# A change to a kernel

A Trainium2 kernel in Tile for eight cores. Each change is traced through the code before it is run; then its result is given, and at the end why.

## The inputs

From the reference program:

~~~python
D_MODEL = 1024
BATCH = 1
SEQ = 2048
DEPTH = 1
N_MEM = 256
RMS_EPS = 1e-6
RG_HEADS = 8
RG_HEAD_DIM = 64
RG_W = RG_HEADS * RG_HEAD_DIM
CONV_WIDTH = 4
LRU_C = 8.0
DA_HEADS = 4
DA_HEAD_DIM = 64
DA_V_DIM = 2 * DA_HEAD_DIM
DA_W = DA_HEADS * DA_V_DIM
LAYER_INDEX = 1
LAMBDA_INIT = 0.8 - 0.6 * math.exp(-0.3 * (LAYER_INDEX - 1))
Q_BLOCK = 128
XA_HEADS = 4
XA_HEAD_DIM = 128
XA_W = XA_HEADS * XA_HEAD_DIM
D_MIX = RG_W + DA_W + XA_W
IN_SPLITS = [RG_W, RG_W,
             DA_HEADS * 2 * DA_HEAD_DIM, DA_HEADS * 2 * DA_HEAD_DIM,
             DA_W, DA_W,
             XA_W, XA_W]
D_IN = sum(IN_SPLITS)
kernel_name = "hymba_style_rglru_diffattn_memxattn_layer"
_first_inputs = setup_float32
_narrow_inputs = setup_float32
~~~

The reference program's inputs, by name, type and shape, before any split over the cores:

~~~text
x: bfloat16 [1, 2048, 1024]
mem: bfloat16 [1, 256, 1024]
g_pre: bfloat16 [1024]
g_mem: bfloat16 [1024]
w_in: bfloat16 [1024, 4096]
w_mem_kv: bfloat16 [1024, 1024]
conv_w: bfloat16 [4, 512]
conv_b: bfloat16 [512]
w_rg_a: bfloat16 [8, 64, 64]
b_rg_a: bfloat16 [512]
w_rg_x: bfloat16 [8, 64, 64]
b_rg_x: bfloat16 [512]
lru_lambda: bfloat16 [512]
lambda_q1: bfloat16 [64]
lambda_k1: bfloat16 [64]
lambda_q2: bfloat16 [64]
lambda_k2: bfloat16 [64]
g_subln: bfloat16 [128]
w_out: bfloat16 [1536, 1024]
g_post: bfloat16 [1024]
~~~

## The kernel

This version passes the check below.

~~~python
import math
import ml_dtypes
import numpy as np
from concourse import bass, mybir
from concourse.replica_groups import get_cc_xor_peer_info
F32 = mybir.dt.float32
BF = mybir.dt.bfloat16
I32 = mybir.dt.int32
AF = mybir.ActivationFunctionType
OP = mybir.AluOpType
AX = mybir.AxisListType
ET = mybir.EngineType
POOL = ET.Pool
LAMBDA_INIT = 0.8 - 0.6 * math.exp(-0.3 * 0)
EPS = 1e-6
RGX, RGG, DQ, DK, DV, DG, XQ, XG = range(8)
SAFE_PROD = (8.0 * 60.0) ** 2
NEG = -1e30
def input_shard_spec():
    return {}
def kernel(tc, ins, outs):
    from contextlib import ExitStack
    nc = tc.nc
    out = outs[0]
    x, mem = ins["x"], ins["mem"]
    sp, act, dve, pe, pool = nc.sync, nc.scalar, nc.vector, nc.tensor, nc.gpsimd
    pid = nc.partition_id()
    h = pid // 2
    j = pid % 2
    ident_np = np.eye(128, dtype=np.float32)
    tri_np = np.triu(np.ones((128, 128), dtype=np.float32))
    neg_np = (1.0 - np.tril(np.ones((128, 128), dtype=np.float32))) * NEG
    cbf = nc.inline_tensor(np.concatenate([ident_np, tri_np, neg_np], axis=1).astype(ml_dtypes.bfloat16), name="cbf_tab")
    jt = np.zeros((8, 128, 4), dtype=np.float32)
    for r in range(8):
        jt[r, :, 0] = r % 2
        jt[r, :, 1] = 1 - r % 2
        jt[r, :, 2] = (1 - r % 2) * NEG
    jtab = nc.inline_tensor(jt, name="j_tab")
    with ExitStack() as es:
        big = es.enter_context(tc.sbuf_pool(name="big", bufs=1))
        wk = es.enter_context(tc.sbuf_pool(name="wk", bufs=2))
        def T(shape, dt, name):
            return big.tile(shape, dt, name=name)
        k_par = [T([128, 1024], BF, f"k_par{m}") for m in range(2)]
        v_par = T([128, 8, 130], BF, "v_par")
        tail_par = T([128, 8, 4], BF, "tail_par")
        carr = T([128, 2, 16], F32, "carr")
        kmax = T([128, 2, 2], F32, "kmax")
        yRA = T([128, 2, 4, 2, 128], BF, "yRA")
        yRD = [T([128, 4, 128], BF, f"yRD{c}") for c in range(2)]
        G = [T([128, 8, 1024], BF, f"G{c}") for c in range(2)]
        consts = T([128, 384], BF, "consts")
        ident, tri, negm = consts[:, 0:128], consts[:, 128:256], consts[:, 256:384]
        jv = T([128, 4], F32, "jv")
        w = T([128, 8, 8, 128], BF, "w")
        wkv = T([128, 8, 2, 128], BF, "wkv")
        wo = T([128, 12, 1024], BF, "wo")
        prow_g = T([16, 128], BF, "prow_g")
        prow = T([16, 128], BF, "prow")
        lamr = T([128, 4, 64], BF, "lamr")
        wga = T([128, 128], BF, "wga")
        wgx = T([128, 128], BF, "wgx")
        gpost = T([128, 1024], BF, "gpost")
        xres = T([128, 2, 1024], BF, "xres")
        early_cm = tc.sbuf_pool(name="early", bufs=1)
        early = early_cm.__enter__()
        xn = early.tile([128, 8, 1024], BF, name="xn")
        memn = T([128, 2, 1024], BF, "memn")
        xv = x[0].rearrange("(i j p) d -> p j i d", j=2, p=128)
        wv = ins["w_in"].rearrange("(k p) (g h f) -> p k h g f", p=128, g=8, h=4)
        def load_x(q):
            sp.dma_start(out=xn[:, 2 * q : 2 * q + 2, :], in_=xv[:, bass.ds(j, 1), 2 * q : 2 * q + 2, :].rearrange("p a i d -> p (a i) d"))
        def load_w(g):
            sp.dma_start(out=w[:, :, g, :], in_=wv[:, :, bass.ds(h, 1), g, :].rearrange("p k a f -> p k (a f)"))
        act.dma_start(out=consts[:], in_=cbf[:, :])
        act.dma_start(out=prow_g[0:8, :], in_=ins["g_pre"].rearrange("(k p) -> k p", p=128))
        act.dma_start(out=prow_g[8:16, :], in_=ins["g_mem"].rearrange("(k p) -> k p", p=128))
        wkvv = ins["w_mem_kv"].rearrange("(k p) (g h f) -> p k h g f", p=128, g=2, h=4)
        load_x(0)
        load_x(1)
        load_x(2)
        load_w(RGX)
        load_x(3)
        for g in (DK, DV, DQ):
            load_w(g)
        sp.dma_start(out=memn[:], in_=mem[0].rearrange("(b p) d -> p b d", p=128))
        for g in range(2):
            sp.dma_start(out=wkv[:, :, g, :], in_=wkvv[:, :, bass.ds(h, 1), g, :].rearrange("p k a f -> p k (a f)"))
        for g in (XQ, RGG, DG, XG):
            load_w(g)
        wov = ins["w_out"].rearrange("(k p) d -> p k d", p=128)
        xr = x[0].rearrange("(c h j p) d -> p c h j d", c=2, h=4, j=2)
        xr4 = x[0].rearrange("(t a j b p) d -> t p a j b d", t=4, a=2, j=2, b=2)
        def load_wo(k):
            pool.memset(wo[0:1, k, 0:1], 0.0)
            sp.dma_start(out=wo[:, k : k + 2, :], in_=wov[:, k : k + 2, :])
        def load_post():
            pool.memset(gpost[0:1, 0:1], 0.0)
            sp.dma_start(out=gpost[:], in_=ins["g_post"].rearrange("(a f) -> a f", a=1).broadcast_to([128, 1024]))
            sp.dma_start(out=xres[:, 0, :], in_=xr[:, 0, bass.ds(h, 1), bass.ds(j, 1), :].rearrange("p a b d -> p (a b d)"))
            for t in (2, 3):
                src = xr4[t, :, bass.ds(pid // 4, 1), bass.ds(j, 1), bass.ds(h % 2, 1), :].rearrange("p a j b d -> p (a j b d)")
                sp.dma_start(out=xres[64 * t - 128 : 64 * t - 64, 1, :], in_=src)
        pool.dma_start(out=jv[:], in_=jtab[bass.ds(pid, 1), :, :].rearrange("a p f -> (a p) f"))
        dve.memset(prow[:], 0.0)
        pool.dma_start(out=prow[0:4, :], in_=ins["conv_w"][:, bass.ds(h * 128, 128)])
        for n, nm in enumerate(["conv_b", "b_rg_a", "b_rg_x", "lru_lambda"]):
            pool.dma_start(out=prow[4 + n : 5 + n, :], in_=ins[nm].rearrange("(a f) -> a f", a=1)[:, bass.ds(h * 128, 128)])
        pool.dma_start(out=prow[8:9, :], in_=ins["g_subln"].rearrange("(a f) -> a f", a=1))
        dve.memset(wga[:], 0.0)
        dve.memset(wgx[:], 0.0)
        for t, nm in ((wga, "w_rg_a"), (wgx, "w_rg_x")):
            for e in range(2):
                pool.dma_start(out=t[64 * e : 64 * e + 64, 64 * e : 64 * e + 64], in_=ins[nm][bass.ds(h * 2 + e, 1), :, :].rearrange("a p f -> (a p) f"))
        for n, nm in enumerate(["lambda_q1", "lambda_k1", "lambda_q2", "lambda_k2"]):
            act.dma_start(out=lamr[:, n, :], in_=ins[nm].rearrange("(a f) -> a f", a=1).broadcast_to([128, 64]))
        eps_c = T([128, 1], F32, "eps_c")
        dve.memset(eps_c[:], EPS)
        c16 = T([128, 1], F32, "c16")
        dve.memset(c16[:], 0.0625)
        ind = T([128, 4], BF, "ind")
        dve.memset(ind[:], 0.0)
        dve.memset(ind[0:64, 0:1], 1.0)
        dve.memset(ind[64:128, 1:2], 1.0)
        dve.memset(ind[:, 2:3], 0.5 ** 0.5)
        ones3 = T([3, 1], BF, "ones3")
        dve.memset(ones3[:], 1.0)
        psS = es.enter_context(tc.psum_pool(name="psS", bufs=4))
        psO = es.enter_context(tc.psum_pool(name="psO", bufs=1))
        slots = {"n": 0, "all": True}
        def stile(dt=F32, n=512):
            slots["n"] += 1
            if slots["all"] and slots["n"] % 2:
                return psO.tile([128, n], dt, name="s_ps", tag=f"o{slots['n'] // 2 % 4}")
            return psS.tile([128, n], dt, name="s_ps", tag="s")
        hnT = T([128, 8, 1024], BF, "hnT")
        memT = T([128, 8, 256], BF, "memT")
        k_own = [T([128, 1024], BF, f"k_own{m}") for m in range(2)]
        v_own = T([128, 8, 130], BF, "v_own")
        tail_own = T([128, 8, 4], BF, "tail_own")
        qz = [T([128, 1024], BF, f"qz{m}") for m in range(2)]
        xqT = T([128, 1024], BF, "xqT")
        kmT = T([128, 256], BF, "kmT")
        vm = T([128, 2, 130], BF, "vm")
        sg = {g: T([128, 1024], BF, f"sg{g}") for g in (RGG, DG, XG)}
        rgx = T([128, 8, 132], BF, "rgx")
        yA = T([128, 2, 4, 2, 128], BF, "yA")
        yD = [T([128, 4, 128], BF, f"yD{c}") for c in range(2)]
        pool.memset(v_own[:, :, 128:130], 1.0)
        pool.memset(vm[:, :, 128:130], 1.0)
        for m in range(2):
            oh = slice(64 - 64 * m, 128 - 64 * m)
            for t in (k_own[m], k_par[m]):
                pool.memset(t[oh, :], 0.0)
                pool.memset(t[64 - 64 * m : 65 - 64 * m, :], 1.0)
            pool.memset(qz[m][oh, :], 0.0)
        ss = T([128, 16], F32, "ss")
        rst = T([128, 16], F32, "rst")
        pG = T([128, 16], F32, "pG")
        gpre, gmem = pG[:, 0:8], pG[:, 8:16]
        def blk(t, b0, n, f=128):
            return t.rearrange("p (b f) -> p b f", f=f)[:, b0 : b0 + n, :]
        def rsqrt_mean(o, s, n):
            act.activation(o, s, AF.Ln, scale=1.0 / n, bias=eps_c[:])
            act.activation(o, o, AF.Exp, scale=-0.5)
        def norm_stats(src, blks, base, late=False):
            hb = []
            for n, b in enumerate(blks):
                sq = wk.tile([128, 1024], BF, name="sqk", tag="sqk")
                col = ss[:, base + b : base + b + 1]
                if n % 2 and not late:
                    dve.scalar_tensor_tensor(sq[:], src[:, b, :], 1.0, src[:, b, :], OP.mult, OP.mult, accum_out=col)
                else:
                    act.activation(sq[:], src[:, b, :], AF.Square, accum_out=col)
                if n % 2:
                    rsqrt_mean(rst[:, base + b - 1 : base + b + 1], ss[:, base + b - 1 : base + b + 1], 1024)
                    for bb in (b - 1, b):
                        t = src[:, bb, :] if late else early.tile([128, 1024], BF, name="hn", tag="hn", bufs=4)
                        dve.tensor_scalar(t if late else t[:], src[:, bb, :], rst[:, base + bb : base + bb + 1], None, OP.mult)
                        hb.append(t)
            return hb
        def norm_tr(hb, dstT, g, col0, late=False):
            W = len(hb) * 128
            for dk in range(8):
                ps = stile(BF, 1024)
                for b, t in enumerate(hb):
                    pe.transpose(ps[:, b * 128 : b * 128 + 128], t[:, dk * 128 : dk * 128 + 128], ident)
                o = dstT[:, dk, col0 : col0 + W]
                if dk % 2 and not late:
                    act.activation(o, ps[:, 0:W], AF.Copy, scale=g[:, dk : dk + 1])
                else:
                    dve.tensor_scalar(o, ps[:, 0:W], g[:, dk : dk + 1], None, OP.mult)
        def projT(g, hf, tag=None):
            ps = psO.tile([128, 512], F32, name="g_ps", tag=tag) if tag else stile()
            for dk in range(8):
                pe.matmul(ps[:], w[:, dk, g, :], hnT[:, dk, hf * 512 : hf * 512 + 512], start=dk == 0, stop=dk == 7)
            return ps
        def gate_half(g, hf, ps=None):
            if ps is None or isinstance(ps, str):
                ps = projT(g, hf, ps)
            th = wk.tile([128, 512], BF, name="th", tag="th")
            act.activation(th[:], ps[:], AF.Tanh, scale=0.5)
            dve.scalar_tensor_tensor(sg[g][:, hf * 512 : hf * 512 + 512], th[:], 1.0, ps[:], OP.add, OP.mult)
        def gate(g):
            for hf in range(2):
                gate_half(g, hf)
        def proj_k(hf):
            cs = slice(hf * 512, hf * 512 + 512)
            ps = projT(DK, hf)
            act.copy(k_own[0][0:64, cs], ps[0:64, :])
            dve.tensor_copy(k_own[1][64:128, cs], ps[64:128, :])
        def proj_v(hf):
            ps = stile()
            for b in range(4):
                for dk in range(8):
                    pe.matmul(ps[:, b * 128 : b * 128 + 128], hnT[:, dk, (4 * hf + b) * 128 : (4 * hf + b) * 128 + 128], w[:, dk, DV, :], start=dk == 0, stop=dk == 7)
            dve.tensor_copy(v_own[:, 4 * hf : 4 * hf + 4, 0:128], blk(ps[:], 0, 4))
        def proj_x(hf):
            ps = projT(RGX, hf)
            act.copy(rgx[:, 4 * hf : 4 * hf + 4, 4:132], blk(ps[:], 0, 4))
            act.copy(tail_own[:, 4 * hf : 4 * hf + 4, :], blk(ps[:], 0, 4)[:, :, 124:128])
        es.enter_context(tc.manual_schedule())
        act.preload_act_table_set("natural_log_exp_and_others")
        pps = stile(BF, 1024)
        pe.transpose(pps[:, 0:16], prow_g[:], ident[0:16, 0:16])
        dve.tensor_copy(pG[:], pps[:, 0:16])
        hb = norm_stats(xn, (0, 1, 2, 3), 0)
        norm_tr(hb[0:2], hnT, gpre, 0)
        norm_tr(hb[2:4], hnT, gpre, 256)
        hb = norm_stats(xn, (4, 5, 6, 7), 0)
        proj_x(0)
        proj_k(0)
        norm_tr(hb[0:2], hnT, gpre, 512)
        norm_tr(hb[2:4], hnT, gpre, 768)
        early_cm.__exit__(None, None, None)
        rgp = es.enter_context(tc.sbuf_pool(name="rgp", bufs=1, reuse_waits="tile"))
        def R(shape, dt, name):
            return rgp.tile(shape, dt, name=name)
        proj_x(1)
        with tc.collective(
            replica_groups=[list(range(8))],
            shared_outs=[k_par[0][:], k_par[1][:], v_par[:], tail_par[:], carr[:], kmax[:], yRA[:], yRD[0][:], yRD[1][:], G[0][:], G[1][:]],
            sems=11,
        ) as cc:
            s_t, s_kv, s_c, s_a, s_y0, s_y1, s_y2, s_g0, s_g1, s_g2, s_g3 = cc.sems
            s_y = (s_y0, s_y1, s_y2)
            def arms():
                for arm in tc.SwitchCoreId([POOL], n=256):
                    def peer(x, arm=arm):
                        p = get_cc_xor_peer_info(arm.logical, x, node_id_4=arm.node_id_4)
                        return p, bin(p.peer_dma_mask).count("1")
                    yield arm, arm.logical % 8, peer
            def send(p, dst, src, sem):
                cc.remote_dma(dst, src, remote_sem=sem, pid=p.peer_pid, routing_id=p.peer_routing_id, dma_engine_mask=p.peer_dma_mask)
            for arm, me, peer in arms():
                p, n = peer(1)
                send(p, tail_par[:], tail_own[:], s_t)
                cc.wait_inc(s_t, n, acquire=[tail_par[:]])
            pT = T([128, 16], F32, "pT")
            pps = stile(BF, 1024)
            pe.transpose(pps[:, 0:16], prow[:], ident[0:16, 0:16])
            dve.tensor_copy(pT[:], pps[:, 0:16])
            cw = pT[:, 0:4]
            cb, ba, bx, lrl, gsub = (pT[:, 4 + n : 5 + n] for n in range(5))
            drv = T([128, 8], F32, "drv")
            ba2, bx2, m4sp, m512sp, gs4, lamn, m8sp = (drv[:, n : n + 1] for n in range(7))
            dve.tensor_scalar(ba2, ba, 0.5, None, OP.mult)
            dve.tensor_scalar(bx2, bx, 0.5, None, OP.mult)
            sp1 = T([128, 4], F32, "sp1")
            dve.tensor_scalar(sp1[:, 2:3], lrl, -1.0, 0.0, OP.mult, OP.max)
            dve.scalar_tensor_tensor(sp1[:, 0:1], sp1[:, 2:3], 2.0, lrl, OP.mult, OP.add)
            act.activation(sp1[:, 1:2], sp1[:, 0:1], AF.Exp, scale=-1.0)
            act.activation(sp1[:, 1:2], sp1[:, 1:2], AF.Ln, bias=1.0)
            dve.tensor_add(sp1[:, 3:4], sp1[:, 1:2], sp1[:, 2:3])
            dve.tensor_scalar(m4sp, sp1[:, 3:4], -4.0, None, OP.mult)
            dve.tensor_scalar(m8sp, sp1[:, 3:4], -8.0, None, OP.mult)
            dve.tensor_scalar(m512sp, sp1[:, 3:4], -512.0, None, OP.mult)
            dve.tensor_scalar(gs4, gsub, 0.5 * (1.0 - LAMBDA_INIT), None, OP.mult)
            lp = T([128, 2, 64], F32, "lp")
            ls = T([128, 2], F32, "ls")
            for n in range(2):
                dve.tensor_mul(lp[:, n, :], lamr[:, 2 * n, :], lamr[:, 2 * n + 1, :])
            dve.tensor_reduce(ls[:], lp[:], AX.X, OP.add)
            act.activation(ls[:], ls[:], AF.Exp)
            dve.tensor_sub(lamn, ls[:, 1:2], ls[:, 0:1])
            dve.tensor_scalar(lamn, lamn, -LAMBDA_INIT, None, OP.add)
            proj_k(1)
            tps = T([128, 9, 4], BF, "tps")
            dve.memset(tps[:, 0, :], 0.0)
            dve.tensor_copy(tps[:, 1:9, :], tail_par[:])
            hal = T([128, 8, 4], F32, "hal")
            dve.tensor_scalar(hal[:], tps[:, 0:8, :], jv[:, 1:2], None, OP.mult)
            dve.scalar_tensor_tensor(rgx[:, :, 0:4], tps[:, 1:9, :], jv[:, 0:1], hal[:], OP.mult, OP.add)
            xc = R([128, 8, 128], F32, "xc")
            xcb = R([128, 1024], BF, "xcb")
            dve.tensor_scalar(xc[:], rgx[:, :, 4:132], cw[:, 3:4], cb, OP.mult, OP.add)
            for k in (2, 1, 0):
                o = xc[:] if k else blk(xcb[:], 0, 8)
                dve.scalar_tensor_tensor(o, rgx[:, :, 1 + k : 129 + k], cw[:, k : k + 1], xc[:], OP.mult, OP.add)
            bq = T([128, 8], F32, "bq")
            nk = T([128, 8], F32, "nk")
            def norms2(pair, col):
                sk = wk.tile([128, 1024], BF, name="sqk", tag="sqk")
                for m in range(2):
                    hr = slice(64 * m, 64 * m + 64)
                    pool.tensor_mul(sk[hr, :], pair[m][hr, :], pair[m][hr, :])
                def mm():
                    ps = stile()
                    for b in range(8):
                        pe.matmul(ps[:, 2 * b : 2 * b + 2], sk[:, b * 128 : b * 128 + 128], ind[:, 0:2], start=True, stop=True)
                    dve.tensor_reduce(col, ps[:, 0:16].rearrange("p (b m) -> p m b", m=2), AX.X, OP.max)
                return mm
            def norms1(src, n, col):
                sk = wk.tile([128, 1024], BF, name="sqk", tag="sqk")
                pool.tensor_mul(sk[:, 0 : 128 * n], src, src)
                def mm():
                    ps = stile()
                    for b in range(n):
                        pe.matmul(ps[:, b : b + 1], sk[:, b * 128 : b * 128 + 128], ind[:, 2:3], start=True, stop=True)
                    dve.tensor_reduce(col, ps[:, 0:n], AX.X, OP.max)
                return mm
            mm_k = norms2(k_own, kmax[:, 0, :])
            hb = norm_stats(memn, (0, 1), 8, True)
            proj_v(0)
            proj_v(1)
            def proj_q(hf):
                ps = projT(DQ, hf)
                act.copy(qz[0][0:64, hf * 512 : hf * 512 + 512], ps[0:64, :])
                dve.tensor_copy(qz[1][64:128, hf * 512 : hf * 512 + 512], ps[64:128, :])
            proj_q(0)
            proj_q(1)
            norm_tr(hb, memT, gmem, 0, True)
            mm_k()
            load_wo(0)
            for arm, me, peer in arms():
                p, n = peer(1)
                for m in range(2):
                    hr = slice(64 * m, 64 * m + 64)
                    send(p, k_par[m][hr, :], k_own[m][hr, :], s_kv)
                send(p, v_par[:], v_own[:], s_kv)
                send(p, kmax[:, 1, :], kmax[:, 0, :], s_kv)
            mm_q = norms2(qz, bq[:, 0:2])
            load_wo(2)
            cown = T([128, 16], F32, "cown")
            def rg_gate(wg, b2, th):
                for hf in range(2):
                    ps = stile()
                    pe.matmul(ps[:], wg[:], xcb[:, hf * 512 : hf * 512 + 512], start=True, stop=True)
                    act.activation(th[:, hf * 512 : hf * 512 + 512], ps[:], AF.Tanh, scale=0.5, bias=b2)
            thr = R([128, 1024], F32, "thr")
            thi = R([128, 1024], BF, "thi")
            a = R([128, 8, 128], F32, "a")
            a2 = R([128, 1024], F32, "a2")
            u = R([128, 8, 128], F32, "u")
            hs = xc[:].rearrange("p b f -> p (b f)")
            af, uf = a[:].rearrange("p b f -> p (b f)"), u[:].rearrange("p b f -> p (b f)")
            rg_gate(wga, ba2, thr)
            rg_gate(wgx, bx2, thi)
            act.activation(a2[:], thr[:], AF.Exp, scale=m8sp, bias=m8sp)
            dve.scalar_tensor_tensor(uf, thi[:], 1.0, xcb[:], OP.add, OP.mult)
            dve.tensor_reduce(cown[:, 0:8], blk(thr[:], 0, 8), AX.X, OP.add)
            dve.tensor_scalar(a2[:], a2[:], 1.0 - 2.0 ** -24, None, OP.min)
            act.preload_act_table_set("natural_log_exp_and_others")
            ps = stile()
            for dk in range(8):
                pe.matmul(ps[:, 0:256], wkv[:, dk, 0, :], memT[:, dk, :], start=dk == 0, stop=dk == 7)
            act.copy(kmT[:], ps[:, 0:256])
            ps = stile()
            for b in range(2):
                for dk in range(8):
                    pe.matmul(ps[:, b * 128 : b * 128 + 128], memT[:, dk, b * 128 : b * 128 + 128], wkv[:, dk, 1, :], start=dk == 0, stop=dk == 7)
            act.copy(vm[:, :, 0:128], blk(ps[:], 0, 2))
            mm_m = norms1(kmT[:], 2, nk[:, 2:3])
            act.activation(a2[:], a2[:], AF.Ln, scale=-0.0625, bias=c16[:])
            act.activation(a2[:], a2[:], AF.Exp, scale=0.5)
            act.activation(af, thr[:], AF.Exp, scale=m4sp, bias=m4sp)
            act.activation(cown[:, 0:8], cown[:, 0:8], AF.Exp, scale=m4sp, bias=m512sp)
            act.preload_act_table_set("exp_and_others")
            for hf in range(2):
                ps = projT(XQ, hf)
                dve.tensor_copy(xqT[:, hf * 512 : hf * 512 + 512], ps[:])
                if not hf:
                    mm_q()
            mm_x = norms1(xqT[:], 8, bq[:, 2:3])
            a0 = T([128, 8, 1], F32, "a0")
            dve.tensor_mul(uf, uf, a2[:])
            dve.tensor_copy(a0[:], a[:, :, 0:1])
            dve.memset(a[:, :, 0:1], 0.0)
            dve.tensor_tensor_scan(hs, af, uf, 0.0, OP.mult, OP.add)
            dve.tensor_copy(cown[:, 8:16], blk(hs, 0, 8)[:, :, 127])
            for arm, me, peer in arms():
                cc.wait_inc(s_kv, 4 * peer(1)[1], acquire=[k_par[0][:], k_par[1][:], v_par[:], kmax[:, 1, :]])
            kx = T([3, 4], F32, "kx")
            kok = T([3, 1], BF, "kok")
            flag = T([1, 1], I32, "flag")
            def flag_maxima():
                dve.tensor_max(nk[:, 0:2], kmax[:, 0, :], kmax[:, 1, :])
                kqb = T([128, 2, 32], BF, "kqb")
                dve.memset(kqb[:], 0.0)
                dve.tensor_copy(kqb[:, 0, 0:3], nk[:, 0:3])
                dve.tensor_copy(kqb[:, 1, 0:3], bq[:, 0:3])
                tp = stile(BF, 1024)
                for n in range(2):
                    pe.transpose(tp[0:32, n * 128 : n * 128 + 128], kqb[:, n, :], ident)
                return tp
            def flag_check(tp):
                dve.tensor_reduce(kx[:, 0:2], tp[0:3, 0:256].rearrange("p (n f) -> p n f", f=128), AX.X, OP.max)
                dve.tensor_mul(kx[:, 2:3], kx[:, 0:1], kx[:, 1:2])
                dve.tensor_scalar(kok[:], kx[:, 2:3], SAFE_PROD, None, OP.is_lt)
                ps = stile()
                pe.matmul(ps[0:1, 0:1], ones3[:], kok[:], start=True, stop=True)
                act.copy(flag[:], ps[0:1, 0:1])
            def yA_parts(c, t):
                if c == 0:
                    return [(yA[:, 0, :, t, :], 0, 4, 128)]
                return [(yA[:, 1, :, t, 64 * e : 64 * e + 64], 8 + 4 * e, 4, 64) for e in range(2)]
            def rg_carry():
                cseq = T([128, 2, 8, 2], F32, "cseq")
                for k in range(2):
                    dve.tensor_copy(cseq[:, k, :, :], carr[:, :, 8 * k : 8 * k + 8].rearrange("p j b -> p b j"))
                cst = T([128, 18], F32, "cst")
                dve.memset(cst[:, 0:1], 0.0)
                dve.tensor_tensor_scan(cst[:, 1:17], cseq[:, 0, :, :].rearrange("p b j -> p (b j)"), cseq[:, 1, :, :].rearrange("p b j -> p (b j)"), 0.0, OP.mult, OP.add)
                cin = T([128, 8, 1], F32, "cin")
                cs2 = cst[:].rearrange("p (b j) -> p b j", j=2)
                dve.tensor_scalar(cin[:], cs2[:, 0:8, 0:1], jv[:, 1:2], None, OP.mult)
                dve.scalar_tensor_tensor(cin[:], cs2[:, 0:8, 1:2], jv[:, 0:1], cin[:], OP.mult, OP.add)
                dve.tensor_mul(cin[:], cin[:], a0[:])
                dve.tensor_add(u[:, :, 0:1], u[:, :, 0:1], cin[:])
            def rg_finish():
                dve.tensor_tensor_scan(hs, af, uf, 0.0, OP.mult, OP.add)
            def rg_gated():
                for o, lo, n, f in yA_parts(0, 0) + yA_parts(1, 0):
                    pool.tensor_mul(o, blk(hs, lo, n, f), blk(sg[RGG][:], lo, n, f))
            XS = 128.0 ** -0.5
            PX = [[T([128, 512], BF, f"PX{c}{m}") for m in range(2)] for c in range(2)]
            def xattn_parts(c):
                P = PX[c]
                ox = wk.tile([128, 4, 128], BF, name="ox", tag="ox")
                def probs():
                    for m in range(2):
                        ps = stile()
                        pe.matmul(ps[:], kmT[:, m * 128 : m * 128 + 128], xqT[:, c * 512 : c * 512 + 512], start=True, stop=True)
                        act.activation(P[m][:], ps[:], AF.Exp, scale=XS)
                def probs_safe():
                    for q in range(4):
                        ps = stile()
                        pe.matmul(ps[:, 0:256], xqT[:, c * 512 + q * 128 : c * 512 + q * 128 + 128], kmT[:], start=True, stop=True)
                        mx = wk.tile([128, 1], F32, name="mx", tag="mx")
                        dve.tensor_reduce(mx[:], ps[:, 0:256], AX.X, OP.max)
                        dve.tensor_scalar(mx[:], mx[:], -XS, None, OP.mult)
                        pq = wk.tile([128, 256], BF, name="pq", tag="pq")
                        act.activation(pq[:], ps[:, 0:256], AF.Exp, scale=XS, bias=mx[:])
                        pt = stile(BF, 1024)
                        for m in range(2):
                            pe.transpose(pt[:, m * 128 : m * 128 + 128], pq[:, m * 128 : m * 128 + 128], ident)
                        for m in range(2):
                            dve.tensor_copy(P[m][:, q * 128 : q * 128 + 128], pt[:, m * 128 : m * 128 + 128])
                def weighted():
                    for qq in range(2):
                        o = stile()
                        for q in range(2):
                            for m in range(2):
                                pe.matmul(o[:, q * 129 : q * 129 + 129], P[m][:, (2 * qq + q) * 128 : (2 * qq + q) * 128 + 128], vm[:, m, 0:129], start=m == 0, stop=m == 1)
                        rx = wk.tile([128, 2], F32, name="rx", tag="rx")
                        dve.reciprocal(rx[:], o[:, 0:258].rearrange("p (q f) -> p q f", f=129)[:, :, 128])
                        o3 = o[:, 0:258].rearrange("p (q f) -> p q f", f=129)[:, :, 0:128]
                        dve.tensor_mul(ox[:, 2 * qq : 2 * qq + 2, :], o3, rx[:].unsqueeze(2).broadcast_to([128, 2, 128]))
                def gated():
                    tp = stile(BF, 1024)
                    for q in range(4):
                        pe.transpose(tp[:, q * 128 : q * 128 + 128], ox[:, q, :], ident)
                    for o, lo, n, f in yA_parts(c, 1):
                        dve.scalar_tensor_tensor(o, blk(tp[:], lo - c * (512 // f), n, f), 0.5, blk(sg[XG][:], lo, n, f), OP.mult, OP.mult)
                return probs, probs_safe, weighted, gated
            xa = [xattn_parts(c) for c in range(2)]
            gate(RGG)
            mm_x()
            mm_m()
            tp = flag_maxima()
            xa[0][0]()
            xa[1][0]()
            flag_check(tp)
            xg0 = projT(XG, 0, "o3")
            slots["all"] = False
            for arm, me, peer in arms():
                tot = 0
                for xx in (0, 1):
                    p, n = peer(xx)
                    send(p, carr[:, me % 2, :], cown[:], s_c)
                    tot += n
                cc.wait_inc(s_c, tot, acquire=[carr[:]])
            for k in (8, 10, 4, 6):
                load_wo(k)
            load_post()
            fv = nc.values_load(flag[:], engines=[ET.PE, ET.Activation, ET.DVE], min_val=0, max_val=3)
            with tc.If(fv < 3):
                for c in range(2):
                    xa[c][1]()
                for m in range(2):
                    row = 64 - 64 * m
                    zt = wk.tile([128, 1024], BF, name="zt", tag="sqk")
                    dve.memset(zt[:], 0.0)
                    for b in range(8):
                        mx4 = wk.tile([128, 8], F32, name="mx4", tag="mx4")
                        dve.memset(mx4[:], NEG)
                        for s, kk in ((0, k_own[m]), (1, k_par[m])):
                            for g0 in range(0, b + 1, 4):
                                nb = min(4, b + 1 - g0)
                                ps = stile()
                                pe.matmul(ps[:, 0 : nb * 128], qz[m][:, b * 128 : b * 128 + 128], kk[:, g0 * 128 : (g0 + nb) * 128], start=True, stop=True)
                                full = nb if g0 + nb <= b else nb - 1
                                slot = 4 * s + 2 * (g0 // 4)
                                if full:
                                    dve.tensor_reduce(mx4[:, slot : slot + 1], ps[:, 0 : full * 128], AX.X, OP.max)
                                if full < nb:
                                    dg = wk.tile([128, 128], F32, name="dg", tag="dg")
                                    pd = ps[:, full * 128 : full * 128 + 128]
                                    if s == 0:
                                        dve.tensor_add(dg[:], pd, negm)
                                    else:
                                        dve.tensor_scalar(dg[:], pd, jv[:, 2:3], None, OP.add)
                                    dve.tensor_reduce(mx4[:, slot + 1 : slot + 2], dg[:], AX.X, OP.max)
                        mm = wk.tile([128, 1], F32, name="mm", tag="mm")
                        dve.tensor_reduce(mm[:], mx4[:], AX.X, OP.max)
                        dve.tensor_scalar(zt[:, b * 128 + row : b * 128 + row + 1], mm[:], -1.0, None, OP.mult)
                    tp = stile(BF, 1024)
                    for b in range(8):
                        pe.transpose(tp[:, b * 128 : b * 128 + 128], zt[:, b * 128 : b * 128 + 128], ident)
                    dve.tensor_copy(qz[m][row : row + 1, :], tp[row : row + 1, :])
            oT = blk(thr[:], 0, 8)
            ob = blk(xcb[:], 0, 8)
            s1 = T([128, 16], F32, "s1")
            def combine(q, O):
                last = q >= 6
                r = wk.tile([128, 2], F32, name="r", tag="r")
                t = wk.tile([128, 128], F32, name="t", tag="t")
                osq = wk.tile([128, 128], F32, name="osq", tag="osq")
                o = oT[:, q, :]
                dve.reciprocal(r[:], O[:, 0:258].rearrange("p (q f) -> p q f", f=129)[:, :, 128])
                if last:
                    act.activation(t[:], O[:, 0:128], AF.Copy, scale=r[:, 0:1])
                else:
                    dve.tensor_scalar(t[:], O[:, 0:128], r[:, 0:1], None, OP.mult)
                dve.tensor_scalar(r[:, 1:2], r[:, 1:2], lamn, None, OP.mult)
                dve.scalar_tensor_tensor(o, O[:, 129:257], r[:, 1:2], t[:], OP.mult, OP.add)
                if last:
                    act.activation(osq[:], o, AF.Square, accum_out=s1[:, q : q + 1])
                else:
                    dve.scalar_tensor_tensor(osq[:], o, 1.0, o, OP.mult, OP.mult, accum_out=s1[:, q : q + 1])
            def norm(q0, n):
                rsqrt_mean(s1[:, 8 + q0 : 8 + q0 + n], s1[:, q0 : q0 + n], 128)
                for q in range(q0, q0 + n):
                    dve.tensor_scalar(ob[:, q, :], oT[:, q, :], s1[:, 8 + q : 9 + q], None, OP.mult)
            def gated(q0, n):
                tp = stile(BF, 1024)
                for q in range(n):
                    pe.transpose(tp[:, q * 128 : q * 128 + 128], ob[:, q0 + q, :], ident)
                dve.scalar_tensor_tensor(yD[q0 // 4][:, q0 % 4 : q0 % 4 + n, :], blk(tp[:], 0, n), gs4, blk(sg[DG][:], q0, n), OP.mult, OP.mult)
            def scores(t, i, s):
                off = max(i - 2 * t, 0) * 128
                W = 256 - off
                kk = k_own if s == 0 else k_par
                P = wk.tile([128, 512], BF, name="P1", tag="P1", bufs=8)
                S = stile()
                for m in range(2):
                    pe.matmul(S[:, m * W : m * W + W], kk[m][:, i * 128 : i * 128 + 128], qz[m][:, t * 256 + off : t * 256 + 256], start=True, stop=True)
                act.activation(P[:, 0 : 2 * W], S[:, 0 : 2 * W], AF.Exp, scale=0.125)
                if i >= 2 * t:
                    d = P[:, 0 : 2 * W].rearrange("p (m w) -> p m w", m=2)[:, :, 0:128]
                    if s == 0:
                        (pool if t == 1 else dve).tensor_mul(d, d, tri.unsqueeze(1).broadcast_to([128, 2, 128]))
                    else:
                        (pool if t == 1 else dve).tensor_scalar(d, d, jv[:, 0:1], None, OP.mult)
                return P
            def values(t, O, i, s, P):
                v = v_own if s == 0 else v_par
                q0 = max(i - 2 * t, 0)
                W = 256 - 128 * q0
                for q in range(q0, 2):
                    for m in range(2):
                        lo = m * W + (q - q0) * 128
                        pe.matmul(O[q][:, m * 129 : m * 129 + 129], P[:, lo : lo + 128], v[:, i, 0:129], start=i == 0 and s == 0 and m == 0, stop=i == 2 * t + q and s == 1, skip_group_check=True)
            AHEAD = 6
            NORM_LAG, GATE_LAG = 3, 6
            def dattn(extra, after):
                units = [(t, i, s) for t in range(4) for i in range(2 * t + 2) for s in (0, 1)]
                events = [(at, n, f) for n, (at, f) in enumerate(extra)]
                Ps, Os = {}, {}
                total = len(units) + AHEAD
                for n in range(total):
                    if n < len(units):
                        Ps[n] = scores(*units[n])
                    for _, _, f in sorted((e for e in events if e[0] == n), key=lambda e: e[1]):
                        f()
                    p = n - AHEAD
                    if p >= 0:
                        t, i, s = units[p]
                        if t not in Os:
                            Os[t] = [psO.tile([128, 512], F32, name=f"o{q}", tag=f"o{2 * (t % 2) + q}") for q in range(2)]
                        values(t, Os[t], i, s, Ps.pop(p))
                        if s == 1 and i >= 2 * t:
                            combine(i, Os[t][i - 2 * t])
                            if i % 2 and t:
                                q0, nq = ((0, 4), (4, 2), (6, 2))[t - 1]
                                events += [
                                    (n + NORM_LAG, len(events), lambda q0=q0, nq=nq: norm(q0, nq)),
                                    (n + GATE_LAG, len(events) + 1, lambda q0=q0, nq=nq: gated(q0, nq)),
                                    (n + GATE_LAG, len(events) + 2, lambda t=t: after(t)),
                                ]
                for _, _, f in sorted((e for e in events if e[0] >= total), key=lambda e: (e[0], e[1])):
                    f()
            def exchange_A():
                for arm, me, peer in arms():
                    for c in range(2):
                        for hx in range(4):
                            p, n = peer(2 * hx)
                            send(p, yRA[:, c, me // 2, :, :], yA[:, c, (me // 2) ^ hx, :, :], s_a)
                    cc.wait_inc(s_a, 2 * sum(peer(2 * hx)[1] for hx in range(4)), acquire=[yRA[:]])
            def exchange(k):
                for arm, me, peer in arms():
                    for hx in range(4):
                        p, n = peer(2 * hx)
                        hh = (me // 2) ^ hx
                        if k == 0:
                            send(p, yRD[0][:, me // 2, :], yD[0][:, hh, :], s_y[0])
                        else:
                            e = k - 1
                            send(p, yRD[1][:, me // 2, 64 * e : 64 * e + 64], yD[1][:, 2 * e + hh // 2, 64 * (hh % 2) : 64 * (hh % 2) + 64], s_y[k])
            def received(k, peer):
                dst = yRD[0][:] if k == 0 else yRD[1][:, :, 64 * k - 64 : 64 * k]
                cc.wait_inc(s_y[k], sum(peer(2 * hx)[1] for hx in range(4)), acquire=[dst])
            def outproj_A(c, hf, ps, types=(0, 1)):
                for t in types:
                    for hh in range(4):
                        pe.matmul(ps[:], yRA[:, c, hh, t, :], wo[:, 8 * t + hh, hf * 512 : hf * 512 + 512], start=t + hh == 0, stop=False, skip_group_check=True)
            def outproj_D(k, hf, ps):
                pr = RANGES[k]
                for hh in range(4):
                    pe.matmul(ps[pr, :], yRD[min(k, 1)][:, hh, pr], wo[:, 4 + hh, hf * 512 : hf * 512 + 512], start=False, stop=hh == 3, skip_group_check=True)
            RANGES = (slice(0, 128), slice(0, 64), slice(64, 128))
            t1s = [wk.tile([128, 1024], BF, name="t1", tag="sqk") for _ in range(2)]
            ov0 = out[0].rearrange("(c r p) d -> c p r d", c=2, r=8)
            ov1 = out[0].rearrange("(t r p) d -> t p r d", t=4, r=8)
            class Finish:
                def __init__(self, k):
                    self.k, self.c, self.pr = k, min(k, 1), RANGES[k]
                    self.sy = wk.tile([128, 4], F32, name="sy", tag="sy", bufs=3)
                    self.t1 = t1s[self.c]
                    self.y = [None, None]
                def square(self, hf, ps):
                    sq = wk.tile([128, 512], BF, name="sq", tag="sq")
                    y = wk.tile([128, 512], F32, name="yg", tag="yg")
                    act.activation(sq[self.pr, :], ps[self.pr, :], AF.Square, accum_out=self.sy[self.pr, hf : hf + 1])
                    if hf:
                        self.total()
                    dve.tensor_mul(y[self.pr, :], ps[self.pr, :], gpost[self.pr, hf * 512 : hf * 512 + 512])
                    self.y[hf] = y
                def total(self):
                    sy = self.sy[self.pr, :]
                    dve.tensor_add(sy[:, 2:3], sy[:, 0:1], sy[:, 1:2])
                def scale(self):
                    sy = self.sy[self.pr, :]
                    act.activation(sy[:, 3:4], sy[:, 2:3], AF.Ln, scale=1.0 / 1024, bias=eps_c[self.pr, :])
                    act.activation(sy[:, 3:4], sy[:, 3:4], AF.Exp, scale=-0.5)
                def emit(self, hf):
                    pr, t1 = self.pr, self.t1
                    cs = slice(hf * 512, hf * 512 + 512)
                    dve.scalar_tensor_tensor(t1[pr, cs], self.y[hf][pr, :], self.sy[pr, 3:4], xres[pr, self.c, cs], OP.mult, OP.add)
                def gather(self, p, me, hf, sem):
                    cs = slice(hf * 512, hf * 512 + 512)
                    slot = me if self.k == 0 else me // 4 * 4 + me % 2 * 2 + me // 2 % 2
                    send(p, G[self.c][self.pr, slot, cs], self.t1[self.pr, cs], sem)
                def gathered(self, peer, me, hfs, sem):
                    if me == 0:
                        cs = slice(hfs[0] * 512, hfs[-1] * 512 + 512)
                        cc.wait_inc(sem, len(hfs) * sum(peer(xx)[1] for xx in range(8)), acquire=[G[self.c][self.pr, :, cs]])
                def store(self, cols, ranks=slice(0, 8), eng=sp):
                    src = G[self.c][self.pr, ranks, cols]
                    dst = ov1[self.k + 1] if self.k else ov0[0]
                    eng.dma_start(out=dst[:, ranks, cols], in_=src, cond=pid == 0)
            f = [Finish(k) for k in range(3)]
            cur = {}
            extra = []
            def burst0(hf, part):
                if part == 0:
                    cur[hf] = stile()
                if part < 2:
                    outproj_A(0, hf, cur[hf], (part,))
                else:
                    outproj_D(0, hf, cur[hf])
                    f[0].square(hf, cur[hf])
            def send0():
                for arm, me, peer in arms():
                    p, n = peer(me)
                    for hf in range(2):
                        f[0].gather(p, me, hf, s_g0)
                    received(1, peer)
                    f[0].gathered(peer, me, (0, 1), s_g0)
                f[0].store(slice(0, 1024), slice(0, 4))
            def send1():
                for arm, me, peer in arms():
                    p, n = peer(me)
                    for hf in range(2):
                        f[1].gather(p, me, hf, s_g1)
            tok = T([1, 64], F32, "tok")
            tok2 = T([1, 64], F32, "tok2")
            def after(t):
                exchange(t - 1)
                if t == 1:
                    for arm, me, peer in arms():
                        received(0, peer)
            extra += [
                (0, lambda: gate_half(XG, 0, xg0)),
                (1, xa[0][2]),
                (2, lambda: gate_half(XG, 1, "o2")),
                (3, xa[1][2]),
                (4, lambda: gate_half(DG, 0, "o3")),
                (6, lambda: gate_half(DG, 1, "o2")),
                (6, lambda: act.preload_act_table_set("natural_log_exp_and_others")),
                (7, xa[0][3]),
                (1, rg_carry),
                (2, rg_finish),
                (9, xa[1][3]),
                (12, rg_gated),
                (12, exchange_A),
            ]
            for hf in range(2):
                for part in range(3):
                    extra.append((26 + 3 * hf + part, lambda hf=hf, part=part: burst0(hf, part)))
            extra += [(33, f[0].scale), (34, lambda: f[0].emit(0)), (35, lambda: f[0].emit(1)), (36, send0)]
            pp = [None, None]
            def tail_A(hf, types):
                pp[hf] = pp[hf] or psO.tile([128, 512], F32, name="pp", tag=f"o{hf}")
                outproj_A(1, hf, pp[hf], types)
            extra.append((47, lambda: tail_A(0, (0, 1))))
            extra.append((47, lambda: tail_A(1, (0,))))
            dattn(extra, after)
            pool.memset(tok[:], 0.0)
            sp.dma_start(out=tok2[:], in_=tok[:])
            f[0].store(slice(0, 1024), slice(4, 8))
            tail_A(1, (1,))
            for hf in range(2):
                outproj_D(1, hf, pp[hf])
                f[1].square(hf, pp[hf])
            f[1].scale()
            f[1].emit(0)
            f[1].emit(1)
            for arm, me, peer in arms():
                received(2, peer)
            send1()
            for hf in range(2):
                outproj_D(2, hf, pp[hf])
                f[2].square(hf, pp[hf])
            f[2].scale()
            for arm, me, peer in arms():
                f[1].gathered(peer, me, (0, 1), s_g1)
            f[1].store(slice(0, 1024))
            for hf, sem in ((0, s_g2), (1, s_g3)):
                f[2].emit(hf)
                for arm, me, peer in arms():
                    p, n = peer(me)
                    f[2].gather(p, me, hf, sem)
                    f[2].gathered(peer, me, (hf,), sem)
                f[2].store(slice(hf * 512, hf * 512 + 512))
~~~

## The check

Each version is built for the chip and then run in the instruction-level simulator with its race detector on. The run must end, and the outputs must be finite and agree with the reference within bounds. A version can fail by a data race, a semaphore race, a deadlock, NaN or inf, wrong values, a read of memory that it has not written, or a refusal by the build. The simulator fills memory that was never written with NaN and refuses most reads of bytes that still belong to an earlier tile. Tile gives a tile its slot at its first write; tiles of one tag take their slots in the order in which the code first writes them, while other ready work may be reordered; a deadlock over slots is found when the kernel is built. The race detector takes semaphore waits and drains, with what follows from them, as order. Queue order serves between TensorE's matmuls and transposes, except in the row-tile case below; on another engine it does not order a compute instruction's write after an earlier compute instruction's read, whatever the distance. It also counts as data races, when nothing orders them, two engines on one PSUM bank and 32-partition quadrant, reads included; two matmuls from different row tiles of one tiling mode into one bank and quadrant; and two Pool instructions in which different Q7 cores both read or both write the same 16 partitions, the cores being counted from each operand's start partition. A wait on an engine's compute instruction covers its earlier compute instructions. Most reads of SBUF or PSUM bytes last written under another tensor's name are refused, padding included.

## Change 1, to the kernel above

~~~diff
--- before.py
+++ after.py
@@ -199,12 +199,13 @@
         def gate_half(g, hf, ps=None):
             if ps is None or isinstance(ps, str):
                 ps = projT(g, hf, ps)
+            gate_out(g, hf, ps, gate_tanh(ps))
+        def gate_tanh(ps):
             th = wk.tile([128, 512], BF, name="th", tag="th")
             act.activation(th[:], ps[:], AF.Tanh, scale=0.5)
+            return th
+        def gate_out(g, hf, ps, th):
             dve.scalar_tensor_tensor(sg[g][:, hf * 512 : hf * 512 + 512], th[:], 1.0, ps[:], OP.add, OP.mult)
-        def gate(g):
-            for hf in range(2):
-                gate_half(g, hf)
         def proj_k(hf):
             cs = slice(hf * 512, hf * 512 + 512)
             ps = projT(DK, hf)
@@ -410,7 +411,7 @@
                 dve.tensor_scalar(kok[:], kx[:, 2:3], SAFE_PROD, None, OP.is_lt)
                 ps = stile()
                 pe.matmul(ps[0:1, 0:1], ones3[:], kok[:], start=True, stop=True)
-                act.copy(flag[:], ps[0:1, 0:1])
+                dve.tensor_copy(flag[:], ps[0:1, 0:1])
             def yA_parts(c, t):
                 if c == 0:
                     return [(yA[:, 0, :, t, :], 0, 4, 128)]
@@ -475,15 +476,20 @@
                         dve.scalar_tensor_tensor(o, blk(tp[:], lo - c * (512 // f), n, f), 0.5, blk(sg[XG][:], lo, n, f), OP.mult, OP.mult)
                 return probs, probs_safe, weighted, gated
             xa = [xattn_parts(c) for c in range(2)]
-            gate(RGG)
+            rgg = []
+            for hf in range(2):
+                ps = projT(RGG, hf, f"o{hf}")
+                rgg.append((RGG, hf, ps, gate_tanh(ps)))
+            slots["all"] = False
             mm_x()
             mm_m()
             tp = flag_maxima()
             xa[0][0]()
             xa[1][0]()
             flag_check(tp)
+            for r in rgg:
+                gate_out(*r)
             xg0 = projT(XG, 0, "o3")
-            slots["all"] = False
             for arm, me, peer in arms():
                 tot = 0
                 for xx in (0, 1):
~~~

### Trace

1. The hunks, in order.
 - `gate_half` is split into `gate_tanh` (tile `th`, pool `wk`, tag "th", bufs=2) and `gate_out` (DVE write of `sg[g]`). `gate` is deleted.
 - In `flag_check`, `act.copy(flag[:], ps[0:1, 0:1])` becomes `dve.tensor_copy`; it touches `flag` (I32, SBUF) and one PSUM word.
 - `gate(RGG)` becomes two `projT(RGG, hf, f"o{hf}")` with their tanh. They use psO tags o0 and o1, one bank each, and both th slots.
 - `slots["all"] = False` moves from after `xg0` to before `mm_x()`. The stile tiles of `mm_x`, `mm_m`, `flag_maxima`, the four `probs` and `flag_check` therefore all take psS tag "s" (bufs=4).
 - The two `gate_out` calls move behind `flag_check`, ahead of `xg0`.

2. Names. `gate(` was called only with RGG, so its removal leaves no caller. `gate_half` calls `gate_out` and `gate_tanh`, defined right after it and before any call runs. The `for r in rgg` variable is at kernel level; `combine` has its own local `r`, and the earlier `for r in range(8)` is finished. The lists hold `(RGG, hf, ps, th)`, matching `gate_out(g, hf, ps, th)`. Closed.

3. Is the new copy legal? It reads a single fp32 word of PSUM and writes int32 in SBUF. The Trainium skill's PSUM page lets VectorE read PSUM, limits it to one PSUM tensor input, and puts its 4-byte rule on PSUM writes only. The output is in SBUF. The value is a sum of three 0/1 flags, so 0 to 3, exact in fp32 and in int32. `min_val=0, max_val=3` still holds.

4. Is `flag` complete when it is loaded? `nc.values_load(flag[:], engines=[ET.PE, ET.Activation, ET.DVE]...)` reads a tile that Tile tracks. The writer is now DVE, and DVE is also one of the readers, so a DVE self-dependency needs a wait. The earlier form had ACT in the same double role. Tile builds RAW edges from the tile's accesses and emits the semaphores, whichever engine wrote. Closed by the dependency on `flag`.

5. psO o0 and o1. Who held them before? Under "all", odd values of `slots["n"]` gave tags o0 to o3 in turn, each with one buffer. Every such tile before this point (`projT(XQ)`, `mm_q`, the kmT and vm tiles and so on) has its last read issued earlier in the code. For XQ that read is `dve.tensor_copy(xqT...)`, for `mm_q` it is the `dve.tensor_reduce`. No deferred closure holds a PSUM tile from before: `mm_x` and `mm_m` call `stile()` only when invoked. So o0 and o1 are released without help from anything later.

6. How long are they held now? o0 is written by eight matmuls, read by ACT tanh, and last read by `gate_out(RGG, 0)` after `flag_check`. The next writer of o0 and o1 is `Os[0]` in `dattn`, created at n=6, behind the `If`. With "all" False no stile can land on them in between. `xg0` takes o3, and `gate_half(XG, 1, "o2")` takes o2. No tag is requested twice while held.

7. Can holding them close a cycle? PE after RGG runs the `mm_x`, `mm_m`, transpose, `probs` and flag matmuls, then `xg0`; none of these needs o0 or o1. DVE runs the two reduces, the `nk` and `kqb` copies, the kx reduce, `kok`, the flag copy, then both `gate_out`. `gate_out` waits only for `th` and `ps`, which come from PE and ACT work issued earlier. ACT runs tanh 0, tanh 1, then four Exp. No edge points back.

8. psS tag "s", with four slots and eight tiles by first write: 1 `mm_x`, 2 `mm_m`, 3 `tp`, 4 and 5 for c=0, 6 and 7 for c=1, 8 flag. `tp` stays live until `dve.tensor_reduce(kx[:, 0:2], tp[0:3, 0:256]...)`, issued after tile 7. Question: does tile 7, in a strict rotation, wait on `tp`'s slot and block?

9. Test of step 8. Even under strict rotation tile 7's matmul would wait for the DVE reduce of `tp`, which needs only the transposes issued before tile 4; no run-time cycle arises. At build, slots come from a free pool. Besides `tp`, the live ones can be only tiles 4 to 6, and their `act.activation(P[m][:], ps[:], AF.Exp...)` reads are all issued before tile 7's matmul, so one can be released without passing `tp`. The unchanged code shows the pool in action: tag "sqk" has two slots, `mm_k`'s `sk` is held over two more sqk tiles of `norm_stats(memn...)`, and its release sits behind `norm_tr(hb...)` on PE, which needs the second of them. Strict rotation would deadlock there, and that code builds. Closed.

10. Tile 8 needs a slot: `tp` is read out by then in code order, and the Exp reads of 4 to 7 are issued. In the `If`, `probs_safe` takes "s" tiles as before, and none is held across the boundary. `xg0` in o3 was already held over it.

11. Tag "th", two slots. th0 and th1 are both live until `gate_out`. The third `th` is `gate_half(XG, 0, xg0)` at n=0 of `dattn`, after both `gate_out` calls in code order. No earlier user exists: `rg_gate` writes `thr` and `thi`. Closed.

12. PSUM bank conflicts. On o0, ACT tanh reads `ps`, and DVE `gate_out` reads the same bank later. The skill counts read against read by two engines as a collision. `gate_out` also reads `th[:]`, the result of that very tanh, so it waits for the tanh to complete. o1 is the same with th1. Tanh 1 and `gate_out` 0 use different banks. On the flag bank, PE writes and DVE reads through a dependency; ACT no longer touches it.

13. A reused psS bank: for tile 5 after tile 1, PE writes after DVE's reduce of tile 1; the release covers all accessors. Tile 8 may follow an Exp-read bank, with a wait on ACT. The skill's rule of guarding by bank is met because each tile fills a bank: 512 fp32 or 1024 bf16 are both 2 KiB. The total stays 4 + 4 banks.

14. Unwritten reads. `mm_x` reads columns 0:8 after eight matmuls write them. `mm_m` reads 0:2. `tp[0:3, 0:256]` is written by transposes into 32 rows and columns 0:256. `gate_out` reads all 512 columns written by `projT`. Each is under its own tile's name.

15. Does anything read `sg[RGG]` too early? Only `rg_gated`, at n=12 of `dattn`, behind both `gate_out` calls; Tile tracks the DVE to Pool edge. The arithmetic is unchanged: (tanh+1)*ps. Tanh and the following Exp both sit in `exp_and_others`, so the ACT order gives the right table.

16. Collectives: the `carr` exchange, `s_c` and its counts are unchanged, and `cown` is finished before this section. No semaphore of the collective is touched.

17. Weighing. No fault was met. The riskiest new access is the DVE read of banks o0 and o1 long after the ACT read, closed by the `th[:]` operand of `gate_out`. Next is `tp` held across four psS tiles, closed by the Exp reads issued before the fourth. The forecast is a pass.

Verdict before the run: it passes the check (chance of passing: 94 in 100).

### Result

The version passed the check.

## Why change 1 passed

A near version deadlocked:

~~~text
concourse.bass_interp.DeadlockException: Deadlock detected!
Tile s_ps_2588 (needed by I-2589, InstMatmult from kernel.py::445) is waiting for a slot of tag 'o2' of pool 'psO' (bufs=1); all of that tag's slots are held by s_ps_2535.
If the tiles on a line above must be live at the same time, raise bufs= for their tag or give some of them another tag.
Core 0, ins I-2590, InstActivation from kernel.py::446 deadlocked waiting for instruction I-2589, InstMatmult from kernel.py::445 to complete in instruction I-2590
Core 0, ins I-2595, InstMatmult from kernel.py::413 deadlocked waiting for instruction I-2589, InstMatmult from kernel.py::445 to start in instruction I-2595
[cut]
~~~

From that version to this one:

~~~diff
--- before.py
+++ after.py
@@ -479,6 +479,7 @@
             rgg = []
             for hf in range(2):
-                ps = projT(RGG, hf)
+                ps = projT(RGG, hf, f"o{hf}")
                 rgg.append((RGG, hf, ps, gate_tanh(ps)))
+            slots["all"] = False
             mm_x()
             mm_m()
@@ -490,5 +491,4 @@
                 gate_out(*r)
             xg0 = projT(XG, 0, "o3")
-            slots["all"] = False
             for arm, me, peer in arms():
                 tot = 0
~~~

The easiest place to break is the long hold on the two RGG projections. Each is read by `gate_tanh` and stays live until `gate_out`, which now stands after `flag_check`. Between them come eight `stile()` tiles.

The near version took the RGG tiles with `projT(RGG, hf)` while `slots["all"]` was still True. One of them landed in a psO tag with bufs=1, and the odd-numbered later tiles came round to that tag four odd tiles on. The message names it: s_ps_2588 waits for tag 'o2', held by s_ps_2535. Counted through the code, the first RGG tile is call 61 of `stile()`, which takes o2, and the fourth `probs` tile is call 69, which takes o2 again. I-2589 and I-2590 are that tile's matmul and Exp, and s_ps_2535 is the first RGG tile.

The cycle closes through queue order. The slot needs DVE's `gate_out`, which sits behind the flag copy. That copy needs the `ones3` matmul, and I-2595 waits on PE for I-2589.

In the passing version `projT(RGG, hf, f"o{hf}")` pins the tiles to o0 and o1, and `slots["all"] = False` before `mm_x()` sends all eight later tiles to psS. There only `tp` is held long, and each Exp read frees its tile. `xg0` uses o3, so nothing asks for o0 or o1 before `Os[0]`. The rule, from the code and the message: under `manual_schedule`, the instruction of a tile waiting for a slot must not stand in its engine's queue ahead of work that the read freeing that slot needs.

On a chip. No chip run of this version is shown, and a pass in the simulator leaves that open.

The trace in hindsight. The forecast was right. Steps 6 and 7 decided it: no `stile()` tile can land on o0 or o1 while they are held, and `gate_out` waits only on work issued earlier. Steps 8 and 9 covered the pressure moved to psS. One detail of step 5 is false: it lists the `projT(XQ)` and kmT tiles among the psO tiles, but they are calls 58, 60 and 56 of `stile()`, all even, and so in psS. The last earlier holders of o0 and o1 are the vm tile (57) and `mm_q` (59), both read earlier in the code, so the step's conclusion stands. Step 9's choice of any free slot over strict rotation was inferred from tag "sqk"; the build's success settles that the four psS slots suffice. The pass also settles the DVE write of `flag` for the checker.

To carry over. When the last read of a PSUM tile is moved behind other work, list the tiles of its tag first written in between, and check that none waits for its slot ahead of the instruction that frees it.
